# A change to a kernel

A Trainium2 kernel in raw Bass. Each change is traced through the code before it is run; then its result is given, and at the end why.

## The inputs

From the reference program:

~~~python
D_MODEL = 1024
BATCH = 1
SEQ = 512
DEPTH = 2
DEC_BATCH = 8
DEC_SEQ = 16
PAST_LEN = 256
CHUNK = 64
Q_BLOCK = 128
N_EVEN = (DEPTH + 1) // 2
N_ODD = DEPTH // 2
ALPHA = (2 * DEPTH) ** 0.25
BETA = (8 * DEPTH) ** -0.25
EPS = 1e-5
NEG_INF = -1e30
MLA_HEADS = 8
Q_LORA = 256
KV_LORA = 128
MLA_NOPE_DIM = 64
MLA_ROPE_DIM = 32
MLA_QK_DIM = MLA_NOPE_DIM + MLA_ROPE_DIM
MLA_V_DIM = 64
MLA_ROPE_THETA = 10000.0
MLA_W = MLA_HEADS * MLA_V_DIM
DIFF_HEADS = 4
DIFF_HD = 64
DIFF_ROT = DIFF_HD // 4
ROPE_THETA = 500000.0
DIFF_W = DIFF_HEADS * 2 * DIFF_HD
SB_HEADS = 16
SB_HD = 64
SB_W = SB_HEADS * SB_HD
EVEN_SECTIONS = (Q_LORA, KV_LORA, MLA_ROPE_DIM, MLA_W, DIFF_W, DIFF_W, DIFF_W, DIFF_W)
EVEN_IN = Q_LORA + KV_LORA + MLA_ROPE_DIM + MLA_W + 4 * DIFF_W
EVEN_OUT = MLA_W + DIFF_W
DV_START = Q_LORA + KV_LORA + MLA_ROPE_DIM + MLA_W + 2 * DIFF_W
kernel_name = 'hybrid_stream_mla_diff_stickbreak_step'
~~~

The reference program's inputs, by name, type and shape:

~~~text
x_prompt: float32 [1, 512, 1024]
x_sample: float32 [8, 16, 1024]
cache_mla_ckv: float32 [1, 8, 256, 128]
cache_mla_krope: float32 [1, 8, 256, 32]
cache_diff_k: float32 [1, 8, 256, 4, 2, 64]
cache_diff_v: float32 [1, 8, 256, 4, 128]
cache_sb_k: float32 [1, 8, 256, 16, 64]
cache_sb_v: float32 [1, 8, 256, 16, 64]
w_in_even: float32 [1, 1024, 2976]
q_norm_g: float32 [1, 256]
w_uq: float32 [1, 256, 768]
kv_norm_g: float32 [1, 128]
w_uk: float32 [1, 128, 8, 64]
w_uv: float32 [1, 128, 8, 64]
diff_lambda_q: float32 [1, 2, 64]
diff_lambda_k: float32 [1, 2, 64]
diff_subln_g: float32 [1, 128]
w_out_even: float32 [1, 1024, 1024]
ln_even_g: float32 [1, 1024]
ln_even_b: float32 [1, 1024]
w_in_odd: float32 [1, 1024, 4096]
w_out_odd: float32 [1, 1024, 1024]
ln_odd_g: float32 [1, 1024]
ln_odd_b: float32 [1, 1024]
~~~

## The kernel

This version passes the check below. Parts that the changes do not touch are left out, as marked.

~~~python
from contextlib import ExitStack
import math
import numpy as np
import concourse.bass as bass
from concourse import mybir
F32 = mybir.dt.float32
BF16 = mybir.dt.bfloat16
ALU = mybir.AluOpType
ACT = mybir.ActivationFunctionType
AX_X = mybir.AxisListType.X
P = 128
D = 1024
KD = D // P
SEQ, STREAMS, NEW, PAST = 512, 8, 16, 256
PT_TILES = SEQ // P
TILES = PT_TILES + 1
S_TILE = PT_TILES
TOK = TILES * P
CKV_SLOTS = 2
STAGES = 3
F32R = mybir.dt.float32r
MASKS = 2 * P + NEW
SMALL = 13
ALPHA = 4 ** 0.25
EPS = 1e-5
MH, NOPE, ROT, MV = 8, 64, 32, 64
QK = NOPE + ROT
QL, KVL = 256, 128
SEC_A = QL + KVL + ROT
DH, HD, DROT = 4, 64, 16
MLA_W = MH * MV
DIFF_W = DH * 2 * HD
LAM_INIT = 0.8 - 0.6 * math.exp(-0.3 * 0)
MLA_SCALE = QK ** -0.5
HEAD_SCALE = HD ** -0.5
GROUPS, GH = 4, 4
GW = GH * HD
DIFF_ROWS = DH * 2 * NEW
QUAD = 2 * NEW
def pipeline(steps, fillers, place, after=None, ahead=None):
    jobs, done, later = [], 0, {}
    turns = len(steps) + 3
    def between(i, here):
        nonlocal done
        if place != here:
            return []
        want = len(fillers) * (i + 1) // turns
        out = [job for bundle in fillers[done:want] for job in bundle]
        done = want
        return later.pop(i, []) + out if place == "end" else out + later.pop(i, [])
    for job in (ahead(steps[0]) if ahead else []):
        jobs.append(job)
    for i in range(turns):
        if i < len(steps):
            jobs.append(("score", steps[i]))
            if steps[i][0] == "D":
                jobs.append(("score2", steps[i]))
            if ahead and i + 1 < len(steps):
                jobs += ahead(steps[i + 1])
        if 1 <= i <= len(steps):
            jobs.append(("weigh", steps[i - 1]))
        jobs += between(i, "turn")
        if 2 <= i < len(steps) + 2:
            jobs.append(("turn", steps[i - 2]))
            if steps[i - 2][0] == "B":
                jobs.append(("turn2", steps[i - 2]))
        jobs += between(i, "value")
        if 3 <= i:
            jobs.append(("value", steps[i - 3]))
            for turns_on, job in (after(steps[i - 3]) if after else []):
                later.setdefault(i + turns_on, []).append(job)
        if i < len(steps) and steps[i][0] in ("B", "BS"):
            jobs.append(("stick", steps[i]))
        jobs += between(i, "end")
    for i in sorted(later):
        jobs += later[i]
    return jobs
def mingle(prompt, samples):
    n = len(prompt) // len(samples)
    return [s for i, one in enumerate(samples) for s in prompt[i * n:(i + 1) * n] + [one]]
HALF = 256
QUARTERS = 4
SECTIONS = [name + i for name in ("A", "G", "dk", "dv", "dq", "gd", "out00", "out01") for i in "01"]
for _g in range(GROUPS):
    SECTIONS += [f"k{_g}", f"v{_g}", f"q{_g}", f"g{_g}"]
SECTIONS += ["out100", "out101", "out110", "out111"]
def convert(*sections):
    return [("cvt", QUARTERS * SECTIONS.index(s) + k) for s in sections for k in range(QUARTERS)]
def beside(bundles, conversions):
    n = len(bundles)
    return [b + conversions[len(conversions) * i // n:len(conversions) * (i + 1) // n] for i, b in enumerate(bundles)]
def flat_jobs(bundles):
    return [job for bundle in bundles for job in bundle]
COMPLETE = (0, 1, 2)
def out_blocks(job):
    _, layer, part, t, _ = job
    if part == 0:
        return range(0, 4)
    if layer == 0 or t in COMPLETE:
        return range(4, 8)
    return range(4, 6) if part == 1 else range(6, 8)
def last_part(layer, t):
    return 1 if layer == 0 or t in COMPLETE else 2
def make_schedule():
    tiles = range(TILES)
    jobs = [("xT", 0, t, h) for t in tiles for h in range(2)] + convert("A0", "A1")
    jobs += [("A", t, 0) for t in tiles]
    jobs += flat_jobs(beside([[("A", t, 1)] for t in tiles], convert("G0"))) + convert("G1") + [("rms",)]
    jobs += [("G", t, 0) for t in tiles]
    jobs += flat_jobs(beside([[("G", t, 1)] for t in tiles], convert("dk0")))
    jobs += [("latT", t) for t in tiles] + [("lam",)]
# ... lines 112 to 119 left out
    fill = [[("clear",), ("dk", 0)]]
# ... lines 121 to 123 left out
    fill += beside([[("dv", t, 0)] for t in tiles], convert("dv1"))
    fill += beside([[("dv", t, 1)] for t in tiles], convert("dq0"))
    fill += [convert("dq1")[:2], convert("dq1")[2:], [("dq", S_TILE)], [("dq", 0)]]
    steps = mingle([("M", t, h) for t in range(PT_TILES) for h in range(MH)], [("MS", b) for b in range(STREAMS)])
    jobs += pipeline(steps, fill, "end", ahead=lambda s: [("cacheT",) + s] if s[0] == "MS" else [])
    jobs += [("dqT", S_TILE), ("dqT", 0), ("om",), ("qblocks",)]
    fill = []
# ... lines 131 to 134 left out
    steps = mingle([("D", t, h) for t in range(PT_TILES) for h in range(DH)], [("DS", b) for b in range(STREAMS)])
    jobs += pipeline(
        steps, fill, "end",
        ahead=lambda s: [("cacheT",) + s + (k,) for k in range(2)] if s[0] == "DS" else [],
        after=lambda s: [(1, ("dsT", s[1]))] if s[0] == "DS" else [(1, ("post", s[1]))] if s[2] == DH - 1 else [])
    jobs += [("gd", S_TILE), ("gate", 3), ("od",)]
    jobs += flat_jobs(beside([[("ogT", t, 0)] for t in tiles], convert("out000")))
# ... lines 142 to 155 left out
    jobs += [("shift", 0, S_TILE)]
    def project(g):
        if g:
            keys = [[("k", g, 0)]] + [[("k", g, t), ("kT", g, t - 1)] for t in tiles[1:]]
        else:
            keys = [[("k", g, 0), ("xT", 1, 2, 0), ("xT", 1, 2, 1)], [("k", g, 1), ("kT", g, 0), ("xT", 1, 3, 0), ("xT", 1, 3, 1)],
                    [("k", g, 2), ("kT", g, 1)], [("k", g, 3), ("kT", g, 2)]]
        fill = beside(keys, convert(f"v{g}"))
        values = [[("v", g, t)] for t in tiles]
        if g:
            values[0] += [("kT", g, S_TILE)]
            fill += beside(values, convert(f"q{g}"))
        else:
            fill += values[:2] + [[("kT", g, 3), ("xT", 1, S_TILE, 0), ("xT", 1, S_TILE, 1), ("k", g, S_TILE)]]
            values[2] += [("kT", g, S_TILE)]
            fill += beside(values[2:], convert(f"q{g}"))
        fill += beside([[("q", g, blk, part)] for blk in range(2) for part in range(2)], convert(f"g{g}"))
        gates = [[("g", g, 0, 0)], [("g", g, 0, 1), ("sig", g, 0)], [("g", g, 1, 0), ("silu", g, 0)], [("g", g, 1, 1), ("sig", g, 1)]]
        return fill + beside(gates, convert(f"k{g + 1}" if g + 1 < GROUPS else "out100")) + [[("silu", g, 1)]]
    jobs += flat_jobs(project(0))
    for g in range(GROUPS):
        jobs += [("gblocks", g)]
        steps = mingle([("B", g, t, blk) for t in range(PT_TILES) for blk in range(2)],
                       [("BS", g, p) for p in range(STREAMS // 2)])
        if g + 1 < GROUPS:
            fill = project(g + 1)
        else:
            fill = [[("ocvt", 0), ("ocvt", 1)], [("ocvt", 2), ("ocvt", 3)]]
            fill += beside([[("out", 1, 0, t, 0)] for t in tiles], convert("out101"))
            fill += beside([[("out", 1, 0, t, 1)] for t in tiles], convert("out110") + [("ocvt", 4), ("ocvt", 5)])
            fill += beside([[("out", 1, 1, t, 0)] for t in (0, 1)], convert("out111"))
            fill += [[("out", 1, 1, 0, 1), ("ln", 1, 0)], [("shift", 1, 0), ("out", 1, 1, 1, 1), ("ln", 1, 1)]]
            fill += [[("shift", 1, 1), ("out", 1, 1, 2, 0)], [("out", 1, 1, 2, 1), ("ln", 1, 2)]]
            fill += [[("shift", 1, 2), ("out", 1, 1, 3, 0), ("out", 1, 1, 3, 1)], [("out", 1, 1, S_TILE, 0), ("out", 1, 1, S_TILE, 1)]]
        jobs += pipeline(
            steps, fill, "value",
            ahead=lambda s: [("cacheT",) + s + (k,) for k in range(2)] if s[0] == "BS" else [],
            after=lambda s: [(1, ("bsT", s[1], s[2]))] if s[0] == "BS"
            else [(1, ("otile", s[2]))] if s[1] == GROUPS - 1 and s[3] == 1 else [])
    jobs += [("otile", S_TILE)]
    for t in (3, S_TILE):
        jobs += [("out", 1, 2, t, 0), ("out", 1, 2, t, 1), ("ln", 1, t)]
    jobs += [("shift", 1, 3), ("shift", 1, S_TILE)]
    return jobs
SLOTS = {"pair0": (0, 1), "pair1": (2, 3), "turn0": (4,), "turn1": (5,), "value0": (6,), "proj0": (7,),
         "score0": (0,), "score1": (1,), "turn2": (2,), "proj1": (3,)}
PLAIN = {"proj": ("proj0", "proj1"), "score": ("score0", "score1"), "turn": ("turn0", "turn1", "turn2"), "value": ("value0",)}
PAIRED = {"proj": ("proj0",), "score": ("pair0", "pair1"), "turn": ("turn0", "turn1"), "value": ("value0",)}
RING_OF = {}
for _k in ("A", "G", "uq", "kn", "vm", "qa", "dq", "dk", "dv", "gd", "om", "out", "k", "v", "q", "g"):
    RING_OF[_k] = "proj"
for _k in ("xT", "latT", "qT", "wukT", "dqT", "dkT", "cacheT", "turn", "turn2", "ogT", "od", "kT", "dsT", "bsT"):
    RING_OF[_k] = "turn"
for _k in ("score", "score2"):
    RING_OF[_k] = "score"
RING_OF["value"] = "value"
def sections_of(job):
    kind = job[0]
    if kind in ("A", "G", "dv"):
        return [f"{kind}{job[2]}"]
    if kind in ("dk", "dq", "gd"):
        return [kind + "0", kind + "1"]
    if kind in ("k", "v", "q", "g"):
        return [f"{kind}{job[1]}"]
    if kind == "out":
        return [f"out{job[1]}{min(job[2], 1)}{job[4]}"]
    return []
def assign_banks(schedule):
    pairs = [i for i, j in enumerate(schedule) if j[0] in ("score", "value") and j[1][0] in ("B", "BS")]
    uses, turns, holder, where = {s: 0 for s in SLOTS}, {}, {}, {}
    for i, job in enumerate(schedule):
        ring = RING_OF.get(job[0])
        if ring:
            slots = (PAIRED if pairs[0] <= i <= pairs[-1] else PLAIN)[ring]
            n = turns.get(slots, 0)
            turns[slots] = n + 1
            slot = slots[n % len(slots)]
            uses[slot] += 1
            before = sorted({holder[b] for b in SLOTS[slot] if b in holder})
            where[job] = (slot, uses[slot], before)
            for b in SLOTS[slot]:
                holder[b] = (slot, uses[slot])
    return where
def turn_blocks(step):
    if step[0] in ("M", "D"):
        return [(j * P, P) for j in range(step[1] + 1)]
    if step[0] == "B":
        return [(j * P, P) for j in range(step[2] + 1)]
    return [(0, P), (P, P), (PAST, NEW)]
def width(step):
    a, n = turn_blocks(step)[-1]
    return a + n
def trunk_kernel(nc, a, out):
    schedule = make_schedule()
    where = assign_banks(schedule)
    steps = [j[1] for j in schedule if j[0] == "score"]
# ... lines 252 to 255 left out
    def sem(name):
        return ctx.enter_context(nc.semaphore(name))
    def alloc(stack, name, shape, dt=F32):
        return stack.enter_context(nc.sbuf_tensor(name, [P] + shape, dt))
    with ctx:
        def sb(name, shape, dt=F32):
            return alloc(ctx, name, shape, dt)
# ... lines 263 to 272 left out
        latT = work8[:, :, :].rearrange("p a b -> p (a b)")[:, 0:3 * TOK].rearrange("p (a b) -> p a b", a=3)
# ... lines 274 to 289 left out
        dv = alloc(l0, "dv", [TILES, DIFF_W])
        dkT = alloc(l0, "dkT", [DH, TOK])
        mlaK = alloc(l0, "mlaK", [MH, SEQ])
        vm = alloc(l0, "vm", [PT_TILES, MLA_W])
        uq = alloc(l0, "uq", [2, MH * QK])
# ... lines 295 to 314 left out
        qT = x_sb[:, :, :].rearrange("p a b -> p (a b)").rearrange("p (h n) -> p h n", h=MH)
# ... lines 316 to 319 left out
        qa = flat(work8)[:, 0:1024].rearrange("p (b n) -> p b n", b=STREAMS)
        wukT = flat(probs)[:, 512:1536].rearrange("p (h n) -> p h n", h=MH)
# ... lines 322 to 324 left out
        dqT = flat(x_sb)[:, 0:DH * TOK].rearrange("p (h n) -> p h n", h=DH)
# ... lines 326 to 338 left out
        kT = alloc(l1, "kT", [2, 2, TOK])
# ... lines 340 to 346 left out
        k_cT = alloc(l1, "k_cT", [2, 2, PAST])
# ... lines 348 to 352 left out
        pair = [ctx.enter_context(nc.psum_tensor(f"pair{i}", [P, 2, 512], F32)) for i in range(2)]
        bank = {b: ctx.enter_context(nc.psum_tensor(b, [P, 512], F32)) for b in ("turn0", "turn1", "value0", "proj0")}
# ... lines 355 to 390 left out
        def ps(job):
            return bank[where[job][0]]
        def score_view(job):
            s = job[1]
            return ps(job)[:, :, 0:width(s)] if s[0] == "B" else ps(job)[:, 0, 0:width(s)]
        def stick_view(s):
            p = probs1[:, nth[s] % 3, :, 0:width(s)]
            return p if s[0] == "B" else p[:, 0, :]
        def wait_filled(eng, job):
            eng.wait_ge(filled[where[job][0]], where[job][1])
        def wait_drained(eng, job):
            eng.wait_ge(drained[where[job][0]], where[job][1])
        def wait_bank(eng, job):
            for b, n in where[job][2]:
                eng.wait_ge(drained[b], n)
        def tok(t):
            return slice(t * P, (t + 1) * P)
        def new(b):
            return slice(SEQ + b * NEW, SEQ + (b + 1) * NEW)
        def ordinal(kinds, pick=lambda j: True):
            js = [j for j in schedule if j[0] in kinds and pick(j)]
            return {j: i + 1 for i, j in enumerate(js)}
# ... lines 413 to 417 left out
        ocvt_no = ordinal(("ocvt", "otile"))
        kn_no = ordinal(("k",))
        blocks_no = ordinal(("qblocks", "gblocks"))
        oval_no = ordinal(("value",), lambda j: j[1][0] in ("DS", "BS"))
        oval_jobs = list(oval_no)
        oval_turns = {j[1]: ("dsT", j[1][1]) if j[1][0] == "DS" else ("bsT",) + j[1][1:] for j in oval_jobs}
        exp_no = {s: i + 1 for i, s in enumerate(
            j for j in schedule if j[0] in ("score", "score2") and j[1][0] in ("M", "MS", "D", "DS"))}
        weigh_no = {s: i + 1 for i, s in enumerate(s for s in exp_steps if s[0] != "M")}
        units = {}
        for j in schedule:
            for sec in sections_of(j):
                units.setdefault(sec, [j, j])[1] = j
        stick_no = {s: i + 1 for i, s in enumerate(sb_steps)}
        w0 = a["w_in_even"].rearrange("a k c -> (a k) c")
        w1 = a["w_in_odd"].rearrange("a k c -> (a k) c")
        wo = [a["w_out_even"].rearrange("a k c -> (a k) c"), a["w_out_odd"].rearrange("a k c -> (a k) c")]
        x_p = a["x_prompt"].rearrange("b (t p) d -> p (b t) d", p=P)
        x_s = a["x_sample"].rearrange("b q d -> (b q) d")
        ckv_cache = a["cache_mla_ckv"].rearrange("a b (h p) c -> p (a b) h c", p=P)
        kr_cache = a["cache_mla_krope"].rearrange("a b (h p) c -> p (a b h) c", p=P)
        dk_cache = a["cache_diff_k"].rearrange("a b (h p) n i d -> p (a b) h (n i d)", p=P)
        dv_cache = a["cache_diff_v"].rearrange("a b (h p) n d -> p (a b) h (n d)", p=P)
        sk_cache = a["cache_sb_k"].rearrange("a b (h p) n d -> p (a b) h (n d)", p=P)
        sv_cache = a["cache_sb_v"].rearrange("a b (h p) n d -> p (a b) h (n d)", p=P)
        y_p = out[0].rearrange("b (t p) d -> t p (b d)", p=P)
        y_s = out[1].rearrange("b q d -> (b q) d")
# ... lines 445 to 458 left out
        def _(sp):
            C_Q, C_G = SEC_A + MLA_W, SEC_A
# ... lines 461 to 498 left out
            def load_diff_k(b):
                sp.dma_start(dk_c[:, b % 2, :, :], dk_cache[:, b, :, :]).then_inc(dk_in[b % 2], 16)
            def load_diff_v(b):
                sp.dma_start(dv_c[:, b % 2, :, :], dv_cache[:, b, :, :]).then_inc(dv_in[b % 2], 16)
            def load_diff_new(b):
                sp.dma_start(newv[0:NEW, :], dv_s[b * NEW:(b + 1) * NEW, :]).then_inc(newv_in, 16)
            def load_latent_new(b):
                sp.dma_start(newckv[0:NEW, b % 2, :], ckv_s[b * NEW:(b + 1) * NEW, :]).then_inc(newckv_in[b % 2], 16)
            def load_stick_k(g, b):
                sp.dma_start(k_c[:, b % 2, :, :], sk_cache[:, b, :, g * GW:(g + 1) * GW]).then_inc(kc_in[b % 2], 16)
            def load_stick_v(g, b):
                sp.dma_start(v_c[:, b % 2, :, :], sv_cache[:, b, :, g * GW:(g + 1) * GW]).then_inc(vc_in[b % 2], 16)
                if b == 0:
                    sp.wait_ge(stored_v[g], 16)
                sp.dma_start(newv1[0:NEW, b % 2, :],
                             sv_s[b * NEW:(b + 1) * NEW, g * GW:(g + 1) * GW]).then_inc(vc_in[b % 2], 16)
            last_m = ("value", ("MS", STREAMS - 1))
            last_diff_score = [j for j in schedule if j[0] == "score2"][-1]
            last_value_before, last_samples_before = ("value", ("B", GROUPS - 2, PT_TILES - 1, 1)), ("value", ("BS", GROUPS - 2, STREAMS // 2 - 1))
            def reload_x(tiles_):
                for t in tiles_:
                    src = x_p[:, t, :] if t < PT_TILES else x_s
                    sp.dma_start(x_sb[:, t, :], src).then_inc(xres_in[t], 16)
            for job in schedule:
                kind = job[0]
                if kind == "cvt" and job[1] + STAGES < QUARTERS * len(SECTIONS):
                    sp.wait_ge(cvt_done, job[1] + 1)
                    load_quarter(job[1] + STAGES)
                if kind == "latT" and job[1] == S_TILE:
                    sp.wait_ge(stored_ckv, 16 * 2)
                    for b in range(2):
# ... lines 530 to 566 left out
                if job == ("q", 0, 1, 1):
                    for b in range(2):
                        load_stick_v(0, b)
                if kind in ("cacheT", "value"):
                    stick = job[2:4] if job[1] == "BS" and job[4] == 1 else job[1][1:] if job[1][0] == "BS" else None
                    if stick:
                        g, pair = stick
                        g, pair = (g, pair + 1) if pair + 1 < STREAMS // 2 else (g + 1, 0)
                        if g < GROUPS:
                            wait_filled(sp, job)
                            for b in (2 * pair, 2 * pair + 1):
                                (load_stick_k if kind == "cacheT" else load_stick_v)(g, b)
                if job == ("ocvt", 3):
                    wait_filled(sp, last_value_before)
                    wait_filled(sp, last_samples_before)
                    sp.wait_ge(stored_vn[0], 16 * PT_TILES * GROUPS // 2)
                    sp.wait_ge(stored_v[GROUPS - 2], 16)
                    for i, name in enumerate(("ln_odd_g", "ln_odd_b")):
                        sp.dma_start(gains1[i], a[name].rearrange("a c -> (a c)").partition_broadcast(P)).then_inc(gains1_in, 16)
        @block.gpsimd
        def _(pool):
            nc.gpsimd.memset(minus_half[:, :], -0.5).then_inc(pool_step, 1)
            pool.wait_ge(pool_step, 1)
            total = 0
            for job in schedule:
                kind = job[0]
                if kind == "rms":
# ... lines 594 to 598 left out
                    pool.wait_ge(stored_ckv, 32)
                    pool.dma_start(ckv_p, lat[:, 0:PT_TILES, QL:QL + KVL]).then_inc(stored_ckv, 16)
                    pool.dma_start(kr_p, lat[:, 0:PT_TILES, QL + KVL:]).then_inc(stored_ckv, 16)
                elif kind == "dk":
                    t = job[1]
# ... lines 604 to 606 left out
                elif kind == "dv" and job[2] == 1:
                    t = job[1]
                    wait_drained(pool, ("dv", t, 0))
                    wait_drained(pool, job)
                    if t < PT_TILES:
                        total += 16
                        pool.dma_start(dv_p[t], dv[:, t, :]).then_inc(stored, 16)
                    else:
                        pool.dma_start(dv_s, dv[:, t, :]).then_inc(stored_dv, 16)
                elif kind == "post":
                    pool.wait_ge(pow_in, pow_no[job])
# ... lines 618 to 622 left out
                elif kind == "shift":
# ... lines 624 to 629 left out
                    if layer == 1:
                        pool.wait_ge(ln_done, n)
                        total += 16
                        pool.dma_start(y_p[t] if t < PT_TILES else y_s, x_sb[:, t, :]).then_inc(stored, 16)
                elif kind in ("k", "v"):
                    _, g, t = job
# ... lines 636 to 641 left out
                    else:
                        pool.dma_start(v_out[:, cols], v_n[:, g % 2, t, :]).then_inc(
                            stored_vn[g % 2] if t < PT_TILES else stored_v[g], 16)
            pool.wait_ge(stored, total)
            pool.wait_ge(stored_ckv, 64)
            pool.wait_ge(stored_dv, 16)
            for g in range(GROUPS):
                pool.wait_ge(stored_v[g], 16)
            for i in range(2):
                pool.wait_ge(stored_kn[i], 16 * TILES * GROUPS // 2)
                pool.wait_ge(stored_vn[i], 16 * PT_TILES * GROUPS // 2)
            pool.wait_ge(stored_rot[0], 16 * 3)
            pool.wait_ge(stored_rot[1], 16 * 2)
        @block.tensor
        def _(pe):
            def mm(o, l, r, first, last):
                return nc.tensor.matmul(o, l, r, start=first, stop=last)
            def product(o, sta, mov, first, last):
                (s_hi, s_lo), (m_hi, m_lo) = sta, mov
                mm(o, s_hi, m_hi, first, False)
                mm(o, s_hi, m_lo, False, False)
                return mm(o, s_lo, m_hi, False, last)
            def x_block(k, cols):
                return xT_hi[:, k, cols], xT_lo[:, k, cols]
            def w_block(sec, c0, n):
                slot = SECTIONS.index(sec) % 2
                return w_hi[:, slot, c0:c0 + n], w_lo[:, slot, c0:c0 + n]
            def wait_quarter(job, sec, quarter):
                if units[sec][0] == job:
                    pe.wait_ge(cvt_done, QUARTERS * SECTIONS.index(sec) + quarter + 1)
            def project(job, t):
                wait_bank(pe, job)
                for i, sec in enumerate(sections_of(job)):
                    n = SEC_A - HALF if sec == "A1" else HALF
                    for k in range(KD):
                        wait_quarter(job, sec, k // 2)
                        m = product(ps(job)[:, i * HALF:i * HALF + n], x_block(k, tok(t)), w_block(sec, k * HALF, n),
                                    k == 0, k == KD - 1)
                m.then_inc(filled[where[job][0]], 1)
            def transposes(job, pieces):
                wait_bank(pe, job)
                for c0, src in pieces:
                    r, c = src.shape
                    i = nc.tensor.transpose(ps(job)[0:c, c0:c0 + r], src, ident[0:r, 0:r])
                i.then_inc(filled[where[job][0]], 1)
            pe.wait_ge(consts_in, 16)
            for job in schedule:
                kind = job[0]
                done = filled[where[job][0]] if job in where else None
                if kind == "xT":
# ... lines 692 to 694 left out
                    else:
                        pe.wait_ge(ln_done, ln_no[("ln", 0, t)])
                    transposes(job, [(i * P, x_sb[:, t, (4 * h + i) * P:(4 * h + i + 1) * P]) for i in range(4)])
                elif kind == "A":
                    for h in range(2):
                        wait_drained(pe, ("xT", 0, job[1], h))
                    project(job, job[1])
                elif kind in ("G", "dq", "dk", "dv", "gd"):
# ... lines 703 to 708 left out
                elif kind == "uq":
                    _, t, h = job
                    wait_drained(pe, ("latT", t))
                    pe.wait_ge(small_in, 16 * SMALL)
                    wait_bank(pe, job)
# ... lines 714 to 721 left out
                elif kind == "kn":
                    h = job[1]
                    for t in range(PT_TILES):
                        wait_drained(pe, ("latT", t))
                    wait_bank(pe, job)
                    mm(ps(job)[0:NOPE, :], w_uk[:, h * NOPE:(h + 1) * NOPE], latT[:, 2, 0:SEQ], True, True).then_inc(done, 1)
                elif kind == "vm":
                    wait_bank(pe, job)
                    mm(ps(job)[:, :], latT[:, 2, tok(job[1])], w_uv[:, :], True, True).then_inc(done, 1)
                elif kind == "wukT":
                    transposes(job, [(i * P, w_uk[:, (4 * job[1] + i) * NOPE:(4 * job[1] + i + 1) * NOPE]) for i in range(4)])
                elif kind == "qa":
                    wait_drained(pe, ("wukT", job[1]))
                    wait_drained(pe, ("qT", S_TILE, job[1]))
                    wait_bank(pe, job)
                    for i in range(4):
# ... lines 738 to 765 left out
                elif kind in ("score", "score2"):
# ... lines 767 to 770 left out
                    if s[0] == "M":
                        _, t, h = s
                        for j in range(4):
                            wait_drained(pe, ("kn", h))
                            wait_drained(pe, ("latT", j))
                        for i in range(2):
                            wait_drained(pe, ("qT", t, i))
# ... lines 778 to 789 left out
                    elif s[0] == "D":
                        _, t, h = s
                        r = slice(HD * (kind == "score2"), HD * (kind == "score2") + HD)
                        for j in range(t + 1):
                            wait_drained(pe, ("dkT", j))
                        wait_drained(pe, ("dqT", t))
                        mm(o[:, 0:n], dqT[r, h, tok(t)], dkT[r, h, 0:n], True, False)
                        mm(o[:, n - P:n], identb[:, :], mask_chunk[:, :], False, True).then_inc(done, 1)
                    elif s[0] == "DS":
                        b = s[1]
                        for i in range(2):
                            wait_drained(pe, ("cacheT",) + s + (i,))
                        wait_drained(pe, ("dkT", S_TILE))
                        pe.wait_ge(blocks_done, blocks_no[("qblocks",)])
                        for h in range(DH):
# ... lines 805 to 808 left out
                    elif s[0] == "B":
                        _, g, t, blk = s
                        for j in range(t + 1):
                            wait_drained(pe, ("kT", g, j))
                        for part in range(2):
                            wait_drained(pe, ("q", g, blk, part))
# ... lines 815 to 820 left out
                    else:
                        _, g, pair = s
                        o = o[:, 0, :]
                        wait_drained(pe, ("kT", g, S_TILE))
                        pe.wait_ge(blocks_done, blocks_no[("gblocks", g)])
                        for i in range(2):
                            wait_drained(pe, ("cacheT",) + s + (i,))
                        quads = [(2 * pair + i, blk, slice((2 * i + blk) * QUAD, (2 * i + blk + 1) * QUAD))
                                 for i in range(2) for blk in range(2)]
# ... lines 830 to 836 left out
                elif kind == "turn":
                    s = job[1]
                    wait_bank(pe, job)
                    if s[0] == "M":
                        wait_drained(pe, ("score", s))
                    elif s in weigh_no:
                        pe.wait_ge(weigh_done, weigh_no[s])
# ... lines 844 to 857 left out
                elif kind == "value":
                    s = job[1]
                    wait_bank(pe, job)
                    wait_drained(pe, ("turn", s))
                    o, w = ps(job), wT1[:, nth[s] % 2, 0, :] if s in stick_no else wT[:, nth[s] % 2, :]
                    blocks = turn_blocks(s)
                    last = len(blocks) - 1
                    if s[0] == "M":
                        h = s[2]
                        for j in range(last + 1):
                            wait_drained(pe, ("vm", j))
                            m = mm(o[:, 0:MV], w[:, tok(j)], vm[:, j, h * MV:(h + 1) * MV], j == 0, j == last)
                    elif s[0] == "MS":
# ... lines 871 to 875 left out
                    elif s[0] == "D":
                        h = s[2]
                        for j in range(last + 1):
                            wait_drained(pe, ("dv", j, h // 2))
                            m = mm(o[:, 0:P], w[:, tok(j)], dv[:, j, h * P:(h + 1) * P], j == 0, j == last)
                    elif s[0] == "DS":
# ... lines 882 to 892 left out
                    elif s[0] == "B":
                        _, g, t, blk = s
                        wait_drained(pe, ("turn2", s))
                        for j in range(last + 1):
                            wait_drained(pe, ("v", g, j))
# ... lines 898 to 916 left out
                elif kind in ("dsT", "bsT"):
                    value = ("value", (kind[:2].upper(),) + job[1:])
                    n = oval_no[value]
                    wait_drained(pe, value)
                    transposes(job, [(0, oval[:, (n - 1) % 2, :])])
                elif kind == "om":
                    wait_drained(pe, ("value", ("MS", STREAMS - 1)))
                    wait_bank(pe, job)
                    for h in range(MH):
                        m = mm(ps(job)[:, h * MV:(h + 1) * MV], o_mlaT[:, h, :], w_uv[:, h * MV:(h + 1) * MV], True, True)
                    m.then_inc(done, 1)
                elif kind == "od":
                    wait_drained(pe, ("dsT", STREAMS - 1))
                    transposes(job, [(h * P, od_T[:, h, :]) for h in range(DH)])
                elif kind == "ogT":
                    _, t, h = job
                    if h == 0:
                        wait_drained(pe, ("value", ("M", t, MH - 1)) if t < PT_TILES else ("om",))
                    else:
                        pe.wait_ge(post_done, t + 1)
                    src = gates if h == 0 else od_n
                    transposes(job, [(i * P, src[:, t, i * P:(i + 1) * P]) for i in range(4)])
                elif kind == "out":
                    _, layer, part, t, h = job
                    if layer == 0:
                        wait_drained(pe, ("ogT", t, part))
                    else:
                        pe.wait_ge(ocvt_done, ocvt_no[("ocvt", 4 * part + 3 if part == 0 else 5)])
                        if part == last_part(layer, t):
                            pe.wait_ge(ocvt_done, ocvt_no[("otile", t)])
                    wait_bank(pe, job)
                    sec = sections_of(job)[0]
# ... lines 949 to 953 left out
                elif kind in ("k", "v"):
                    _, g, t = job
                    for h in range(2):
                        wait_drained(pe, ("xT", 1, t, h))
                    project(job, t)
                elif kind == "kT":
# ... lines 960 to 971 left out
        def transposed(job):
            h, t = (job[3], job[2]) if job[0] == "xT" else (job[2], job[1])
            ks = slice(4 * h, 4 * h + 4)
            return (lambda buf: buf[:, ks, tok(t)]), ps(job)[:, :].rearrange("p (k n) -> p k n", k=4)
        def words_of(n):
            if SECTIONS[n // QUARTERS] != "A1":
                return lambda buf: buf
            return lambda buf: buf.rearrange("p (k c) -> p k c", k=2)[:, :, 0:SEC_A - HALF]
        def heads_of(job):
            if job[0] == "otile":
                return slice(2 * GROUPS - 2, 2 * GROUPS), tok(job[1])
            return slice(job[1], job[1] + 1), slice(0, TOK)
        def wait_heads(eng, job):
            wait_filled(eng, units[f"g{GROUPS - 1}"][1])
            g = GROUPS - 1 if job[0] == "otile" else job[1] // 2
            if job != ("otile", S_TILE):
                t = job[1] if job[0] == "otile" else PT_TILES - 1
                wait_drained(eng, ("value", ("B", g, t, 1)))
            if job[0] == "ocvt" or job[1] == S_TILE:
                wait_drained(eng, ("bsT", g, STREAMS // 2 - 1))
        @block.scalar
        def _(act):
            steps_done = [0]
            def link(ins):
                steps_done[0] += 1
                ins.then_inc(act_step, 1)
                act.wait_ge(act_step, steps_done[0])
            for job in schedule:
                kind = job[0]
                done = drained[where[job][0]] if job in where else None
# ... lines 1002 to 1013 left out
                elif kind in ("ocvt", "otile"):
# ... lines 1015 to 1024 left out
                elif kind == "gd":
                    wait_filled(act, job)
                    if job[1] == 0:
                        wait_filled(act, ("dqT", PT_TILES - 1))
                    if job[1] >= 2:
                        act.wait_ge(post_done, job[1] - 1)
                    nc.scalar.activation(rot[:, job[1] % 2, :], ps(job)[:, :], ACT.Silu).then_inc(done, 1)
                elif kind == "uq":
                    _, t, h = job
                    wait_filled(act, job)
                    n = MH * QK // 2
                    nc.scalar.copy(uq[:, t % 2, h * n:(h + 1) * n], ps(job)[:, 0:n]).then_inc(done, 1)
                elif kind == "qT":
                    _, t, h = job
                    wait_filled(act, job)
                    src = ps(job)[:, :].rearrange("p (k n) -> p k n", k=4)
                    if t < PT_TILES:
                        nc.scalar.mul(qT[0:QK, 4 * h:4 * h + 4, tok(t)], src[0:QK], MLA_SCALE).then_inc(done, 1)
                    else:
                        nc.scalar.mul(qT[0:NOPE, 4 * h:4 * h + 4, tok(t)], src[0:NOPE], MLA_SCALE)
# ... lines 1045 to 1047 left out
                elif kind == "vm":
                    wait_filled(act, job)
                    nc.scalar.copy(vm[:, job[1], :], ps(job)[:, :]).then_inc(done, 1)
                elif kind == "qa":
                    wait_filled(act, job)
# ... lines 1053 to 1065 left out
                elif kind == "dv":
                    wait_filled(act, job)
                    nc.scalar.copy(dv[:, job[1], job[2] * HALF:(job[2] + 1) * HALF], ps(job)[:, 0:HALF]).then_inc(done, 1)
                elif kind == "cacheT" and job[1] == "DS" or kind == "cacheT" and job[1] == "BS" and job[4] == 0:
                    wait_filled(act, job)
# ... lines 1071 to 1082 left out
                elif kind == "score":
                    s = job[1]
                    e, z = stick_view(s), score_view(job)
                    if stick_no[s] > 3:
                        last = sb_steps[stick_no[s] - 4]
                        wait_filled(act, ("turn2" if last[0] == "B" else "turn", last))
                    wait_filled(act, job)
                    link(nc.scalar.activation(e, z, ACT.Abs))
                    link(nc.scalar.activation(e, e, ACT.Exp, scale=-1.0))
                    nc.scalar.activation(e, e, ACT.Ln, bias=1.0).then_inc(soft_done, 1)
                elif kind == "weigh" and job[1] in stick_no:
                    s = job[1]
                    p = stick_view(s)
                    wait_drained(act, ("score", s))
                    nc.scalar.activation(p, p, ACT.Exp).then_inc(stick_done, 1)
                elif kind == "turn" and job[1][0] == "B":
# ... lines 1099 to 1132 left out
                elif kind == "v":
                    _, g, t = job
                    wait_filled(act, job)
                    if g >= 2 and t == 0:
                        act.wait_ge(stored_vn[g % 2], 16 * PT_TILES * (g // 2))
                        act.wait_ge(stored_v[g - 2], 16)
                    nc.scalar.copy(v_n[:, g % 2, t, :], ps(job)[:, 0:GW]).then_inc(done, 1)
                elif kind == "q":
                    _, g, blk, part = job
                    wait_filled(act, job)
                    nc.scalar.mul(qT1[:, g % 2, blk, part * TOK // 2:(part + 1) * TOK // 2], ps(job)[:, 0:TOK // 2],
                                  HEAD_SCALE).then_inc(done, 1)
                elif kind == "g":
                    _, g, blk, part = job
                    wait_filled(act, job)
                    if g >= 2:
                        wait_drained(act, ("value", ("B", g - 2, PT_TILES - 1, 1)))
                        wait_drained(act, ("bsT", g - 2, STREAMS // 2 - 1))
                    nc.scalar.copy(gT[:, g % 2, blk, part * TOK // 2:(part + 1) * TOK // 2], ps(job)[:, 0:TOK // 2]).then_inc(done, 1)
                elif kind == "sig":
                    _, g, blk = job
                    for part in range(2):
                        wait_drained(act, ("g", g, blk, part))
                    if gate_no[job] > 1:
                        act.wait_ge(gates_done, gate_no[job] - 1)
                    link(nc.scalar.activation(gtmp, gT[:, g % 2, blk, :], ACT.Abs))
                    link(nc.scalar.activation(gtmp, gtmp, ACT.Exp, scale=-1.0))
                    nc.scalar.activation(gtmp, gtmp, ACT.Ln, bias=1.0).then_inc(gate_e, 1)
                elif kind == "silu":
# ... lines 1162 to 1170 left out
        def _(dve):
            v = nc.vector
            steps_done = [0]
            def link(ins):
                steps_done[0] += 1
                ins.then_inc(dve_step, 1)
                dve.wait_ge(dve_step, steps_done[0])
            def rotate(x1, x2, cos, sin, t1, t2):
                v.tensor_tensor(t1, x1, sin, ALU.mult)
                link(v.tensor_tensor(t2, x2, sin, ALU.mult))
                v.tensor_tensor(x1, x1, cos, ALU.mult)
                link(v.tensor_tensor(x2, x2, cos, ALU.mult))
                link(v.tensor_tensor(x1, x1, t2, ALU.subtract))
                return v.tensor_tensor(x2, x2, t1, ALU.add)
            v.memset(kr_c[:, 0:2 * ROT], 0.0).then_inc(setup_done, 1)
            for job in schedule:
# ... lines 1187 to 1199 left out
                elif kind in ("ocvt", "otile"):
# ... lines 1201 to 1253 left out
                elif kind == "uqrope":
                    t = job[1]
                    for h in range(2):
                        wait_drained(dve, ("uq", t, h))
                    if t:
                        dve.wait_ge(uq_done, t)
# ... lines 1260 to 1285 left out
                elif kind == "dkT":
                    wait_filled(dve, job)
                    v.tensor_copy(dkT[:, :, tok(job[1])], ps(job)[:, :].rearrange("p (k n) -> p k n", k=4)).then_inc(done, 1)
                elif kind == "cacheT" and job[1] == "MS":
                    b = job[2]
# ... lines 1291 to 1297 left out
                elif kind in ("score", "score2") and ("score", job[1]) in exp_no:
# ... lines 1299 to 1301 left out
                    wait_filled(dve, job)
                    v.tensor_reduce(st[:, 0, r:r + 1], ps(job)[:, 0:width(s)], AX_X, ALU.max, negate=True).then_inc(max_done, 1)
                elif kind == "stick":
                    s = job[1]
# ... lines 1306 to 1312 left out
                    link(i)
                    v.tensor_tensor(e, z, e, ALU.subtract).then_inc(drained[where[("score", s)][0]], 1)
                elif kind == "weigh" and job[1] in weigh_no:
                    s = job[1]
                    n, r = width(s), nth[s] % 8
                    p = probs[:, nth[s] % 3, 0:n]
                    wait_drained(dve, ("score", s))
                    if s[0] == "D":
                        wait_drained(dve, ("score2", s))
                    link(v.reciprocal(coef[:, 0, r:r + 1], stats[:, 1, r:r + 1]))
                    if s[0] == "MS":
                        v.tensor_scalar(p, p, coef[:, 0, r:r + 1], None, ALU.mult).then_inc(weigh_done, 1)
                    elif s[0] == "D":
                        p2 = probs2[:, nth[s] % 2, 0:n]
# ... lines 1327 to 1468 left out
_INS = ['x_prompt', 'x_sample', 'cache_mla_ckv', 'cache_mla_krope', 'cache_diff_k', 'cache_diff_v', 'cache_sb_k',
# ... lines 1470 to 1472 left out
_OUTS = [(1, SEQ, D), (STREAMS, NEW, D), (1, 1, SEQ, KVL), (1, 1, SEQ, ROT), (1, 1, SEQ, DH, 2, HD),
# ... lines 1474 to 1487 left out
    def rope(rot, theta):
        half = rot // 2
        inv = np.exp(np.float32(-math.log(theta)) * np.arange(half, dtype=np.float32) * np.float32(2.0 / rot))
        ang = pos[:, None] * inv[None, :].astype(np.float32)
        both = np.concatenate([np.cos(ang), np.sin(ang)], 1).astype(np.float32)
        return np.ascontiguousarray(both.reshape(TILES, P, rot).transpose(1, 0, 2))
    return {"c_ident": np.eye(P, dtype=np.float32), "c_masks": masks, "c_sel": sel, "c_sign": sign,
            "c_ropem": rope(ROT, 10000.0), "c_roped": rope(DROT, 500000.0)}
def kernel(**inputs):
# ... lines 1497 to 1500 left out
    for name, x in list((n, inputs[n]) for n in _INS) + list(shape_constants().items()):
        x = np.ascontiguousarray(x)
        arrays[f"in_{name}_dram"] = x
        aps[name] = nc.dram_tensor(f"in_{name}_dram", x.shape, mybir.dt.from_np(x.dtype), kind="ExternalInput").ap()
    outs = [nc.dram_tensor(f"out_{i}_dram", shape, F32, kind="ExternalOutput").ap() for i, shape in enumerate(_OUTS)]
# ... lines 1506 to 1509 left out
~~~

## The check

Each version is built for the chip and then run in the instruction-level simulator with its race detector on. The run must end, and the outputs must be finite and agree with the reference within bounds. A version can fail by a data race, a semaphore race, a deadlock, NaN or inf, wrong values, a read of memory that it has not written, or a refusal by the build. The simulator fills memory that was never written with NaN and refuses most reads of bytes that still belong to an earlier tile. The race detector takes semaphore waits and drains, with what follows from them, as order. Queue order serves between TensorE's matmuls and transposes, except in the row-tile case below; on another engine it does not order a compute instruction's write after an earlier compute instruction's read, whatever the distance. It also counts as data races, when nothing orders them, two engines on one PSUM bank and 32-partition quadrant, reads included; two matmuls from different row tiles of one tiling mode into one bank and quadrant; and two Pool instructions in which different Q7 cores both read or both write the same 16 partitions, the cores being counted from each operand's start partition. A wait on an engine's compute instruction covers its earlier compute instructions. Most reads of SBUF or PSUM bytes last written under another tensor's name are refused, padding included.

## Change 1, to the kernel above

~~~diff
--- before.py
+++ after.py
@@ -62,16 +62,59 @@
         jobs += between(i, "turn")
         if 2 <= i < len(steps) + 2:
             jobs.append(("turn", steps[i - 2]))
-            if steps[i - 2][0] == "B":
-                jobs.append(("turn2", steps[i - 2]))
         jobs += between(i, "value")
         if 3 <= i:
             jobs.append(("value", steps[i - 3]))
             for turns_on, job in (after(steps[i - 3]) if after else []):
                 later.setdefault(i + turns_on, []).append(job)
-        if i < len(steps) and steps[i][0] in ("B", "BS"):
-            jobs.append(("stick", steps[i]))
         jobs += between(i, "end")
+    for i in sorted(later):
+        jobs += later[i]
+    return jobs
+COST = {"k": 2.9, "v": 2.9, "q": 3.5, "g": 3.5, "out": 2.8, "kT": 0.25, "xT": 0.5}
+def cost(bundle):
+    return sum(COST.get(job[0], 0.0) for job in bundle)
+def share(bundles, room):
+    total, out, i, spent = sum(map(cost, bundles)), [], 0, 0.0
+    for k in range(len(room)):
+        want, turn = total * sum(room[:k + 1]) / sum(room), []
+        while i < len(bundles) and (k == len(room) - 1 or spent + cost(bundles[i]) / 2 <= want):
+            spent += cost(bundles[i])
+            turn.append(bundles[i])
+            i += 1
+        out.append(turn)
+    return out
+ROOM = {"3": 0.5, "2": 0.8, "1": 1.1, "0": 1.4, "S": 1.2}
+def stick_pipeline(steps, fills, after):
+    jobs, later = [], {}
+    for i in range(len(steps) + 3):
+        now = steps[i] if i < len(steps) else None
+        fill = fills[i] if i < len(fills) else []
+        if now and (i == 0 or now[1] != steps[i - 1][1]):
+            jobs.append(("gblocks", now[1]))
+        if now:
+            jobs.append(("score", now))
+        for bundle in fill[:1]:
+            jobs += bundle
+        if 2 <= i < len(steps) + 2:
+            s = steps[i - 2]
+            jobs.append(("turn", s))
+            if s[0] == "B":
+                jobs.append(("turn2", s))
+        for bundle in fill[1:]:
+            jobs += bundle
+        if i + 2 < len(steps) and steps[i + 2][0] == "BS":
+            jobs += [("cacheT",) + steps[i + 2] + (k,) for k in range(2)]
+        jobs += later.pop(i, [])
+        if i >= 3:
+            s = steps[i - 3]
+            jobs.append(("value", s))
+            for turns_on, job in after(s):
+                later.setdefault(i + turns_on, []).append(job)
+        if 1 <= i <= len(steps):
+            jobs.append(("weigh", steps[i - 1]))
+        if now:
+            jobs.append(("stick", now))
     for i in sorted(later):
         jobs += later[i]
     return jobs
@@ -91,7 +134,7 @@
     return [b + conversions[len(conversions) * i // n:len(conversions) * (i + 1) // n] for i, b in enumerate(bundles)]
 def flat_jobs(bundles):
     return [job for bundle in bundles for job in bundle]
-COMPLETE = (0, 1, 2)
+COMPLETE = (1, 2, 3)
 def out_blocks(job):
     _, layer, part, t, _ = job
     if part == 0:
@@ -173,42 +216,41 @@
         gates = [[("g", g, 0, 0)], [("g", g, 0, 1), ("sig", g, 0)], [("g", g, 1, 0), ("silu", g, 0)], [("g", g, 1, 1), ("sig", g, 1)]]
         return fill + beside(gates, convert(f"k{g + 1}" if g + 1 < GROUPS else "out100")) + [[("silu", g, 1)]]
     jobs += flat_jobs(project(0))
+    steps, fills = [], []
     for g in range(GROUPS):
-        jobs += [("gblocks", g)]
-        steps = mingle([("B", g, t, blk) for t in range(PT_TILES) for blk in range(2)],
-                       [("BS", g, p) for p in range(STREAMS // 2)])
         if g + 1 < GROUPS:
-            fill = project(g + 1)
+            order = [(3, 0), (0, 0), (2, 0), (1, 0), (3, 1), (0, 1), (2, 1), (1, 1)]
+            steps += mingle([("B", g, t, blk) for t, blk in order], [("BS", g, p) for p in range(STREAMS // 2)])
+            fills += share(project(g + 1), [ROOM[s] for s in ("3", "0", "S", "2", "1", "S", "3", "0", "S", "2", "1", "S")])
         else:
+            for p, t in enumerate((3, 2, 1, 0)):
+                steps += [("BS", g, p), ("B", g, t, 0), ("B", g, t, 1)]
             fill = [[("ocvt", 0), ("ocvt", 1)], [("ocvt", 2), ("ocvt", 3)]]
             fill += beside([[("out", 1, 0, t, 0)] for t in tiles], convert("out101"))
             fill += beside([[("out", 1, 0, t, 1)] for t in tiles], convert("out110") + [("ocvt", 4), ("ocvt", 5)])
-            fill += beside([[("out", 1, 1, t, 0)] for t in (0, 1)], convert("out111"))
-            fill += [[("out", 1, 1, 0, 1), ("ln", 1, 0)], [("shift", 1, 0), ("out", 1, 1, 1, 1), ("ln", 1, 1)]]
-            fill += [[("shift", 1, 1), ("out", 1, 1, 2, 0)], [("out", 1, 1, 2, 1), ("ln", 1, 2)]]
-            fill += [[("shift", 1, 2), ("out", 1, 1, 3, 0), ("out", 1, 1, 3, 1)], [("out", 1, 1, S_TILE, 0), ("out", 1, 1, S_TILE, 1)]]
-        jobs += pipeline(
-            steps, fill, "value",
-            ahead=lambda s: [("cacheT",) + s + (k,) for k in range(2)] if s[0] == "BS" else [],
-            after=lambda s: [(1, ("bsT", s[1], s[2]))] if s[0] == "BS"
-            else [(1, ("otile", s[2]))] if s[1] == GROUPS - 1 and s[3] == 1 else [])
+            fill += beside([[("out", 1, 1, t, 0)] for t in (3, 2)], convert("out111"))
+            fill += [[("out", 1, 1, 3, 1), ("ln", 1, 3)], [("out", 1, 1, 2, 1), ("shift", 1, 3), ("ln", 1, 2)]]
+            fill += [[("out", 1, 1, 1, 0), ("shift", 1, 2)], [("out", 1, 1, 1, 1), ("ln", 1, 1)]]
+            fill += [[("out", 1, 1, S_TILE, 0)], [("out", 1, 1, S_TILE, 1)]]
+            fill += [[("shift", 1, 1), ("out", 1, 1, 0, 0)], [("out", 1, 1, 0, 1)]]
+            fills += share(fill, [1.0] * 15)
+    jobs += stick_pipeline(
+        steps, fills,
+        lambda s: [(1, ("bsT", s[1], s[2]))] if s[0] == "BS" else [(1, ("otile", s[2]))] if s[1] == GROUPS - 1 and s[3] == 1 else [])
     jobs += [("otile", S_TILE)]
-    for t in (3, S_TILE):
+    for t in (S_TILE, 0):
         jobs += [("out", 1, 2, t, 0), ("out", 1, 2, t, 1), ("ln", 1, t)]
-    jobs += [("shift", 1, 3), ("shift", 1, S_TILE)]
+    jobs += [("shift", 1, S_TILE), ("shift", 1, 0)]
     return jobs
 SLOTS = {"pair0": (0, 1), "pair1": (2, 3), "turn0": (4,), "turn1": (5,), "value0": (6,), "proj0": (7,),
          "score0": (0,), "score1": (1,), "turn2": (2,), "proj1": (3,)}
-PLAIN = {"proj": ("proj0", "proj1"), "score": ("score0", "score1"), "turn": ("turn0", "turn1", "turn2"), "value": ("value0",)}
-PAIRED = {"proj": ("proj0",), "score": ("pair0", "pair1"), "turn": ("turn0", "turn1"), "value": ("value0",)}
-RING_OF = {}
-for _k in ("A", "G", "uq", "kn", "vm", "qa", "dq", "dk", "dv", "gd", "om", "out", "k", "v", "q", "g"):
-    RING_OF[_k] = "proj"
-for _k in ("xT", "latT", "qT", "wukT", "dqT", "dkT", "cacheT", "turn", "turn2", "ogT", "od", "kT", "dsT", "bsT"):
-    RING_OF[_k] = "turn"
-for _k in ("score", "score2"):
-    RING_OF[_k] = "score"
-RING_OF["value"] = "value"
+SHARED = ("turn0", "turn1", "value0", "proj0")
+PLAIN = {"score": ("score0", "score1"), "other": SHARED + ("proj1", "turn2")}
+PAIRED = {"score": ("pair0", "pair1"), "other": SHARED}
+RING_OF = {k: "score" for k in ("score", "score2")}
+for _k in ("A", "G", "uq", "kn", "vm", "qa", "dq", "dk", "dv", "gd", "om", "out", "k", "v", "q", "g", "xT", "latT", "qT", "wukT",
+           "dqT", "dkT", "cacheT", "turn", "turn2", "ogT", "od", "kT", "dsT", "bsT", "value"):
+    RING_OF[_k] = "other"
 def sections_of(job):
     kind = job[0]
     if kind in ("A", "G", "dv"):
@@ -221,7 +263,7 @@
         return [f"out{job[1]}{min(job[2], 1)}{job[4]}"]
     return []
 def assign_banks(schedule):
-    pairs = [i for i, j in enumerate(schedule) if j[0] in ("score", "value") and j[1][0] in ("B", "BS")]
+    pairs = [i for i, j in enumerate(schedule) if j[0] == "score" and j[1][0] in ("B", "BS")]
     uses, turns, holder, where = {s: 0 for s in SLOTS}, {}, {}, {}
     for i, job in enumerate(schedule):
         ring = RING_OF.get(job[0])
@@ -429,6 +471,7 @@
             for sec in sections_of(j):
                 units.setdefault(sec, [j, j])[1] = j
         stick_no = {s: i + 1 for i, s in enumerate(sb_steps)}
+        last_value = {j[1][1]: j for j in schedule if j[0] == "value" and j[1][0] == "B"}
         w0 = a["w_in_even"].rearrange("a k c -> (a k) c")
         w1 = a["w_in_odd"].rearrange("a k c -> (a k) c")
         wo = [a["w_out_even"].rearrange("a k c -> (a k) c"), a["w_out_odd"].rearrange("a k c -> (a k) c")]
@@ -514,7 +557,7 @@
                              sv_s[b * NEW:(b + 1) * NEW, g * GW:(g + 1) * GW]).then_inc(vc_in[b % 2], 16)
             last_m = ("value", ("MS", STREAMS - 1))
             last_diff_score = [j for j in schedule if j[0] == "score2"][-1]
-            last_value_before, last_samples_before = ("value", ("B", GROUPS - 2, PT_TILES - 1, 1)), ("value", ("BS", GROUPS - 2, STREAMS // 2 - 1))
+            last_samples_before = ("value", ("BS", GROUPS - 2, STREAMS // 2 - 1))
             def reload_x(tiles_):
                 for t in tiles_:
                     src = x_p[:, t, :] if t < PT_TILES else x_s
@@ -576,8 +619,8 @@
                             wait_filled(sp, job)
                             for b in (2 * pair, 2 * pair + 1):
                                 (load_stick_k if kind == "cacheT" else load_stick_v)(g, b)
-                if job == ("ocvt", 3):
-                    wait_filled(sp, last_value_before)
+                if job == ("ocvt", 5):
+                    wait_filled(sp, last_value[GROUPS - 2])
                     wait_filled(sp, last_samples_before)
                     sp.wait_ge(stored_vn[0], 16 * PT_TILES * GROUPS // 2)
                     sp.wait_ge(stored_v[GROUPS - 2], 16)
@@ -984,9 +1027,10 @@
         def wait_heads(eng, job):
             wait_filled(eng, units[f"g{GROUPS - 1}"][1])
             g = GROUPS - 1 if job[0] == "otile" else job[1] // 2
-            if job != ("otile", S_TILE):
-                t = job[1] if job[0] == "otile" else PT_TILES - 1
-                wait_drained(eng, ("value", ("B", g, t, 1)))
+            if job[0] == "ocvt":
+                wait_drained(eng, last_value[g])
+            elif job[1] < S_TILE:
+                wait_drained(eng, ("value", ("B", g, job[1], 1)))
             if job[0] == "ocvt" or job[1] == S_TILE:
                 wait_drained(eng, ("bsT", g, STREAMS // 2 - 1))
         @block.scalar
@@ -1146,7 +1190,7 @@
                     _, g, blk, part = job
                     wait_filled(act, job)
                     if g >= 2:
-                        wait_drained(act, ("value", ("B", g - 2, PT_TILES - 1, 1)))
+                        wait_drained(act, last_value[g - 2])
                         wait_drained(act, ("bsT", g - 2, STREAMS // 2 - 1))
                     nc.scalar.copy(gT[:, g % 2, blk, part * TOK // 2:(part + 1) * TOK // 2], ps(job)[:, 0:TOK // 2]).then_inc(done, 1)
                 elif kind == "sig":
~~~

### Trace

1. The diff in order.
- `pipeline` loses its stick jobs. `cost`, `share`, `ROOM` and `stick_pipeline` are added, which set the order of the layer-1 steps and of the fills beside them.
- `COMPLETE` becomes (1, 2, 3). This alters `out_blocks` and `last_part`.
- The group loop builds one flat `steps` and `fills`. The tile order changes, and the last group begins each triple with BS.
- The final jobs finish S_TILE and tile 0.
- Banks: one "other" ring over turn0, turn1, value0, proj0 (plus proj1 and turn2 when plain). `pairs` is taken from scores only.
- `last_value` is added. The SP gains load moves to `("ocvt", 5)`. `wait_heads` and the `g` copy use `last_value`.

2. Step numbering. Groups 0 to 2 give 8 B and 4 BS each, with `mingle` n = 2, so the order is B B BS and BS sits at 2, 5, 8, 11 of each group. Group 2 is steps 24..35. Group 3 is BS 36, B(3,0) 37, B(3,1) 38, BS 39, B(2,0) 40, B(2,1) 41, BS 42, B(1,0) 43, B(1,1) 44, BS 45, B(0,0) 46, B(0,1) 47. Each `share` over 12 rooms returns 12 lists, so fills 0..35 serve groups 0 to 2, and the 15 lists of group 3 serve iterations 36..50.

3. Shared ring. Is a bank reused before its reader is done? `before = sorted({holder[b] for b in SLOTS[slot] if b in holder})` records the previous holder of each bank, and `wait_bank` waits for its drained count. Use n+1 is filled only after drain n, so increments from ACT and DVE on one slot stay in sequence. At the switch to pairs, pair1 covers banks 2 and 3 and picks up turn2 and proj1. The first ten `xT` jobs write 512 columns on 128 partitions in each of the six plain slots, so no bank of that ring begins unwritten. Closed by `eng.wait_ge(drained[b], n)`.

4. Stick buffers. ACT at score i waits for turn2 (or turn) of step i-3, whose job sits in iteration i-1, so it is earlier on PE. The turn of step i-2 needs weigh(i-2), which is in iteration i-1. `wT1` alternates: the turn of step i-2 reuses the buffer of step i-4, whose value is in iteration i-1. No wait points forward here.

5. `cacheT` two steps ahead. At iteration 33 the jobs for step 35 are issued, and at iteration 34 those for step 36, before `score` of step 35. `k_cT` is `[2, 2, PAST]`. Does step 36 overwrite what score 35 reads? The draining copies are left out, and with them any wait beyond ACT's printed `wait_filled(act, job)`, so it stays open. If they wait for score 35 filled, PE can reach it: between them lie value(31) and nothing needing the cacheT drains, and score 35's pair bank is drained by stick 33.

6. `bsT` and `oval`. Steps 35 and 36 are adjacent BS: their values are at 38 and 39. `bsT` for 35 is in `later[39]`, before value(36). `oval` has two slots by `(n - 1) % 2`, so these two use different slots. The schedule order is sound.

7. Cache loads. The value of ("BS",2,3) at iteration 38 triggers the v load for group 3 with `stored_v[3]`. The group-3 v projections are group-2 fills, so they are earlier. The k load follows cacheT(35,1) at iteration 33 and serves cacheT(36) at 34. No cycle appears.

8. `share` for the last group. `COST` gives 2.8 to each `out` and zero to cvt, ocvt, ln and shift. The `out` bundles are 5 of part 0 h 0, 5 of part 0 h 1, then (3,0), (2,0), (3,1), (2,1), (1,0), (1,1), (S,0), (S,1), (0,0), (0,1): 20 in all, total 56. Bundle m is taken at the first k with 2.8m + 1.4 <= 56(k+1)/15 = 3.733(k+1).
- m=0: 1.4 <= 3.733, k=0, iteration 36, together with ocvt 0..3.
- m=9, carrying ocvt 4 and 5 (six conversions over five bundles): 26.6 > 26.13, so k=7, iteration 43. `last_value[2]` is B(2,1,1), step 34, value at 37, and its bsT is at 39, so these are satisfied.
- m=10, out (3,0): 29.4 <= 29.87, k=7, iteration 43.
- m=11, out (2,0): 32.2 > 29.87 and <= 33.6, k=8, iteration 44.
- m=14, out (1,0): 40.6 <= 41.07, k=10, iteration 46.

9. Is each `otile` ahead of the `out` that needs it? It is added as `(1, ("otile", s[2]))` when the value of B(3,t,1) is emitted.
- t=3: step 38, value at 41, otile at 42. Out (3,0) at 43 comes later, so it closes.
- t=2: step 41, value at 44, `later[45]`. Out (2,0) is at 44, one iteration before otile 2. Inside iteration 44 the fill bundles also stand before `jobs.append(("value", s))`. The order on PE is therefore out(1,1,2,0), then value(B,3,2,1).

10. The wait for that job. `last_part(1, 2)` returns 1 since 2 is in `COMPLETE`. With part == 1 PE executes `pe.wait_ge(ocvt_done, ocvt_no[("otile", t)])`. By schedule order `ocvt_no` is: ocvt 0..3 = 1..4, otile 3 = 5, ocvt 4 and 5 = 6 and 7, otile 2 = 8. PE waits for 8 with seven such jobs ahead of it. The otile bodies are left out, but the printed `wait_heads`, made for otile and ocvt, has `wait_drained(eng, ("value", ("B", g, job[1], 1)))`, here the value of B(3,2,1). Its drain needs its fill, which is a PE matmul behind the blocked wait. Even a writer without that wait could not produce right heads, since their value matmul has not run.

11. Could the count reach 8 otherwise? Later ordinals belong to otile 1, otile 0 and otile S, all behind otile 2 on the in-order engine loop. Two increments per job would let 8 be met early, but that would contradict `ocvt_no` as an ordinal. The cycle holds: PE waits for otile 2, and otile 2 waits for PE's value.

12. Tile 1 has the same shape: step 44, value at 47, otile at 48, while out(1,1,1,0) is at 46. Tile 0 uses part 2 after the pipeline, and its part-1 out waits only for ocvt 5. The gains load at ocvt 5 (iteration 43) follows value(34) and value(35), at 37 and 38, so it is sound.

13. Weighing. The cycle of steps 9 to 11 follows from printed lines and occurs on every schedule. The `k_cT` question of step 5 would be met earlier if its wait were missing, but its lines are left out and it remains only possible. The forecast is a hang on PE at out(1,1,2,0).

Verdict before the run: it deadlocks (chance of passing: 6 in 100).

### Result

The version failed with a data race.

~~~text
RaceCondition: Single-core race (core 0)
WRITE(k_cT) without proper synchronization with prior op READ(k_cT) which is PE instruction #5132, but this WRITE is only synchronized with PE instructions through #5125.
Prior Instruction I-8211 :  PE Matmult wait:S[drained_value0]>=101 out=[dt.float32@pair1_set:[[1024, 32], [1, 256]]] in=[dt.float32@k_cT_set:[[1024, 128], [1, 256]], dt.float32@qblk1_set+384:[[512, 128], [1, 32]]] start_tensor_calc=True stop_tensor_calc=True tile_size=(128, 32) tile_position=(0, 0) 
Current Instruction I-10526 : ACT TensorCopy wait:S[filled_proj0]>=102 out=[dt.float32@k_cT_set:[[1024, 128], [1, 512]]] in=[dt.float32@proj0_set:[[512, 128], [1, 512]]]  update:S[drained_proj0]++1
~~~

## Trying a fix

The read, PE #5132, is in `score` of step 35: `qblk1_set+384` means pair 3, and `pair1` fits an odd step. ACT's write follows `filled_proj0>=102`, which is `cacheT` of step 36 with `k` = 0, and covers PE only through #5125. The new `i + 2` line issues that job in iteration 34, ahead of score 35, since steps 35 and 36 are both BS; `k_cT` holds one pair. Step 5 left this open. The repair here puts the transposes behind score 35, so an adjacent BS gets them one iteration later and others keep two. The fills slip likewise: `out` (2,0) at iteration 44 and (1,0) at 46 precede `otile` 2 and 1, at 45 and 48, as steps 9 to 12 found. S_TILE and tile 0 need neither, so they go first.

~~~diff
--- before.py
+++ after.py
@@ -104,6 +104,7 @@
         for bundle in fill[1:]:
             jobs += bundle
-        if i + 2 < len(steps) and steps[i + 2][0] == "BS":
-            jobs += [("cacheT",) + steps[i + 2] + (k,) for k in range(2)]
+        for n in (i + 1, i + 2):
+            if n < len(steps) and steps[n][0] == "BS" and (steps[n - 1][0] == "BS") == (n == i + 1):
+                jobs += [("cacheT",) + steps[n] + (k,) for k in range(2)]
         jobs += later.pop(i, [])
         if i >= 3:
@@ -229,14 +230,14 @@
             fill += beside([[("out", 1, 0, t, 0)] for t in tiles], convert("out101"))
             fill += beside([[("out", 1, 0, t, 1)] for t in tiles], convert("out110") + [("ocvt", 4), ("ocvt", 5)])
-            fill += beside([[("out", 1, 1, t, 0)] for t in (3, 2)], convert("out111"))
-            fill += [[("out", 1, 1, 3, 1), ("ln", 1, 3)], [("out", 1, 1, 2, 1), ("shift", 1, 3), ("ln", 1, 2)]]
+            fill += beside([[("out", 1, 1, t, 0)] for t in (3, S_TILE)], convert("out111"))
+            fill += [[("out", 1, 1, 3, 1), ("ln", 1, 3)], [("out", 1, 1, S_TILE, 1), ("shift", 1, 3)]]
+            fill += [[("out", 1, 1, 0, 0)], [("out", 1, 1, 0, 1)]]
+            fill += [[("out", 1, 1, 2, 0)], [("out", 1, 1, 2, 1), ("ln", 1, 2)]]
             fill += [[("out", 1, 1, 1, 0), ("shift", 1, 2)], [("out", 1, 1, 1, 1), ("ln", 1, 1)]]
-            fill += [[("out", 1, 1, S_TILE, 0)], [("out", 1, 1, S_TILE, 1)]]
-            fill += [[("shift", 1, 1), ("out", 1, 1, 0, 0)], [("out", 1, 1, 0, 1)]]
             fills += share(fill, [1.0] * 15)
     jobs += stick_pipeline(
         steps, fills,
         lambda s: [(1, ("bsT", s[1], s[2]))] if s[0] == "BS" else [(1, ("otile", s[2]))] if s[1] == GROUPS - 1 and s[3] == 1 else [])
-    jobs += [("otile", S_TILE)]
+    jobs += [("shift", 1, 1), ("otile", S_TILE)]
     for t in (S_TILE, 0):
         jobs += [("out", 1, 2, t, 0), ("out", 1, 2, t, 1), ("ln", 1, t)]
~~~

`filled` of `cacheT` 36 now also covers score 35. By the `share` arithmetic `out` (2,0) falls in iteration 48 and (1,0) in 49, behind their `otile` jobs. The plain ring resumes after score 47; only three ring jobs stand before stick 47, likely on turn1, value0 and proj0, so none waits for pair1. Left-out `ln`, `shift` and `gblocks` waits may still hide a fault, which is the main risk. A pass is more likely than not. Chance of passing: 77 in 100.

The patched version passed the check.

The pass confirms that the `k_cT` race is gone and that no hang follows; it was not run on a chip. The patch cures both faults by order alone, without a new wait. It gives up the two-step lead of `cacheT` for step 36. The regrouped `out` jobs and the later `("shift", 1, 1)` were not tested apart, so neither is proven needed by a run. That ring use before stick 47 is safe rests partly on left-out schedule lines.

## Why change 1 failed

The deciding rule comes from the message: a write must be synchronized with the earlier read, and a wait on a PE job covers only PE work ahead of it. Before the change, `pipeline` put `ahead(steps[i + 1])` after `("score", steps[i])`, so the transposes' own fill count covered the previous reads.

The second fault has its own rule: on an in-order engine, a wait may not need a result whose producer stands later in that engine's own queue.

The Trainium skill's architecture overview calls unsynced concurrent access to the same memory a real hazard. On a chip ACT could replace sample data before score 35 reads it (not run).

The trace in hindsight. Step 5 reached the right pair, asked "Does step 36 overwrite what score 35 reads?" and left it open. Step 13 then ranked it as only possible.

It allowed that a wait in the left-out lines might guard the buffer. Waits for the fill of score 35 before the writes of `k_cT` would have done so, since PE can pass value 31 and reach score 35 without the drains of step 36's `cacheT`. The message shows that ACT's write was ordered only behind PE work through #5125, so it had no such wait. The old order in `pipeline` gave the protection without one, and the diff visibly left it behind.

The hang of steps 9 to 12 recounts correctly. It was never reached, since the race comes about ten iterations earlier. The patched version lacks it: S_TILE and tile 0 fill the gap, out (2,0) moves to iteration 48, after `otile` 2 at 45, and out (1,0) to 49, after `otile` 1 at 48. The forecast of a hang named a fault that is likely real, but not the first one to show.

To carry over. When a prefetch moves from one step ahead to two and several groups are joined in one pipeline, check the closest pair of users at each group border: the refill of a single-copy buffer must be ordered after the last read of the old contents, for instance because the wait it already has is on a job issued behind that read, or by a wait for the read itself that the reading engine can still reach.
